# A change to a kernel

A Trainium2 kernel in Tile. Each change is traced through the code before it is run; then its result is given, and at the end why.

## The inputs

From the reference program:

~~~python
D_MODEL = 2048
BATCH = 1
SEQ = 256
DEPTH = 1
EPS = 1e-6
SSD_WIDTH = D_MODEL // 2
SSD_HEAD_DIM = 64
SSD_HEADS = SSD_WIDTH // SSD_HEAD_DIM
SSD_GROUPS = 2
SSD_STATE = 128
SSD_CONV = 4
SSD_CHUNK = 128
ATT_WIDTH = D_MODEL - SSD_WIDTH
ATT_HEAD_DIM = 128
ATT_HEADS = ATT_WIDTH // ATT_HEAD_DIM
ATT_KV_HEADS = 4
IDX_HEADS = 16
IDX_HEAD_DIM = 64
IDX_TOPK_MAX = 256
Q_BLOCK = 128
D_FF = 4 * D_MODEL
MIX_WIDTH = SSD_WIDTH + ATT_WIDTH
DT_COL_SCALE = 0.1
N_Z = SSD_WIDTH
N_BC = SSD_GROUPS * SSD_STATE
CONV_CH = SSD_WIDTH + 2 * N_BC
N_DT = SSD_HEADS
N_Q = ATT_HEADS * ATT_HEAD_DIM
N_KV = ATT_KV_HEADS * ATT_HEAD_DIM
N_QI = IDX_HEADS * IDX_HEAD_DIM
N_KI = IDX_HEAD_DIM
N_WI = IDX_HEADS
IN_SIZES = (N_Z, CONV_CH, N_DT, N_Q, N_KV, N_KV, N_QI, N_KI, N_WI)
IN_WIDTH = N_Z + CONV_CH + N_DT + N_Q + 2 * N_KV + N_QI + N_KI + N_WI
kernel_name = "hymba_ssd_dsa_hybrid"
_drawn_inputs = setup_inputs
def setup_inputs(seed: int = 0) -> dict:
    key = jax.random.key(seed)
    ks = jax.random.split(key, 20)
    f32 = jnp.float32
    nrm = lambda k, shape, s: jax.random.normal(k, shape, f32) * s
    gain = lambda k, shape: 1.0 + 0.02 * jax.random.normal(k, shape, f32)
    x = jax.random.normal(ks[0], (BATCH, SEQ, D_MODEL), f32)
    col_scale = jnp.ones((IN_WIDTH,), f32).at[N_Z + CONV_CH:N_Z + CONV_CH + N_DT].set(DT_COL_SCALE)
    w_in = nrm(ks[1], (DEPTH, D_MODEL, IN_WIDTH), D_MODEL ** -0.5) * col_scale
    conv_w = nrm(ks[2], (DEPTH, SSD_CONV, CONV_CH), SSD_CONV ** -0.5)
    conv_b = nrm(ks[3], (DEPTH, CONV_CH), 0.01)
    u = jax.random.uniform(ks[4], (DEPTH, SSD_HEADS), f32)
    dt0 = jnp.exp(u * (jnp.log(0.1) - jnp.log(0.001)) + jnp.log(0.001))
    dt_bias = dt0 + jnp.log(-jnp.expm1(-dt0))
    a_log = jnp.log(jax.random.uniform(ks[5], (DEPTH, SSD_HEADS), f32, 1.0, 16.0))
    d_skip = 1.0 + 0.1 * jax.random.normal(ks[6], (DEPTH, SSD_HEADS), f32)
    return {
        "x": x,
        "g_mix": gain(ks[7], (DEPTH, D_MODEL)),
        "w_in": w_in,
        "conv_w": conv_w,
        "conv_b": conv_b,
        "dt_bias": dt_bias,
        "a_log": a_log,
        "d_skip": d_skip,
        "g_ssd": gain(ks[8], (DEPTH, SSD_WIDTH)),
        "g_q": gain(ks[9], (DEPTH, ATT_HEAD_DIM)),
        "g_k": gain(ks[10], (DEPTH, ATT_HEAD_DIM)),
        "g_kidx": gain(ks[11], (DEPTH, IDX_HEAD_DIM)),
        "w_out": nrm(ks[12], (DEPTH, MIX_WIDTH, D_MODEL), MIX_WIDTH ** -0.5),
        "g_mlp": gain(ks[13], (DEPTH, D_MODEL)),
        "w_up": nrm(ks[14], (DEPTH, D_MODEL, D_FF), D_MODEL ** -0.5),
        "w_down": nrm(ks[15], (DEPTH, D_FF, D_MODEL), D_FF ** -0.5),
    }
def setup_inputs(seed=0):
    import zlib
    import numpy as np
    out = dict(_drawn_inputs(seed))
    spreads = {}
    factors = {'conv_b': 7.509, 'g_ssd': 4.752, 'g_q': 8.0, 'g_k': 8.0, 'g_kidx': 4.74, 'g_mlp': 3.415}
    for name, (base, spread) in spreads.items():
        noise = np.random.default_rng([zlib.crc32(name.encode()), seed]).standard_normal(out[name].shape)
        drawn = base * np.exp(spread * noise) if base else spread * noise
        out[name] = __import__('jax').numpy.asarray(drawn.astype(out[name].dtype))
    for name, factor in factors.items():
        out[name] = (out[name] * factor).astype(out[name].dtype)
    return out
~~~

## The kernel

This version passes the check below. Parts that the changes do not touch are left out, as marked.

~~~python
from contextlib import ExitStack
import numpy as np
import concourse.bass as bass
import concourse.tile as tile
from concourse import mybir
from concourse._compat import with_exitstack
F32 = mybir.dt.float32
F32R = mybir.dt.float32r
I32 = mybir.dt.int32
AF = mybir.ActivationFunctionType
OP = mybir.AluOpType
AX = mybir.AxisListType
P = 128
D = 2048
T = 256
NB = T // P
KT = D // P
DFF = 8192
EPS = 1e-6
NEG = -3.0e38
TAKEN = -3.4e38
MASKED = -1.0e30
TOPK = 64
HP = 600
WARM = 9
WB = 5
RB = 4
SPARE = 64
SHIFT = 16
SHIFT_W = 32
RUN = 4
STEP = 16
CUTS = {(0, 0): 320, (2, 1): 144, (4, 0): 160, (6, 1): 160, (8, 0): 160}
FIRST_W = 32
Z0, XBC0, DT0, Q0, K0, V0, QI0, KI0, WI0, END = (
    0, 1024, 2560, 2576, 3600, 4112, 4624, 5648, 5712, 5728)
M0W = 304
IN_BLOCKS = [
    ("k", [(K0, V0)]),
    ("m0", [(KI0, END), (DT0, Q0), (V0, V0 + 208)]),
    ("qi", [(QI0, KI0)]),
# ... lines 42 to 48 left out
PAIRED = ("qi", "xbc")
VC = {}
# ... lines 51 to 54 left out
NVC = _at
VR = {}
# ... lines 57 to 60 left out
NVR = _at
@with_exitstack
def hymba_kernel(ctx: ExitStack, tc: tile.TileContext, xn, xt, w_in, w_out, w_up, w_down, vcol, vrow, out):
    nc = tc.nc
    ctx.enter_context(tc.manual_schedule(engines={nc.tensor.engine}))
    keep = ctx.enter_context(tc.tile_pool(name="keep", bufs=1))
    wts = ctx.enter_context(tc.tile_pool(name="wts", bufs=1))
    small = ctx.enter_context(tc.tile_pool(name="small", bufs=2))
    ps = ctx.enter_context(tc.tile_pool(name="ps", bufs=4, space=bass.MemoryType.PSUM))
    mid_stack = ExitStack()
    mid = mid_stack.enter_context(tc.tile_pool(name="mid", bufs=1))
    u4 = dict(tag="u4", bufs=6)
    u2 = dict(tag="u2", bufs=6)
    Y = dict(k=20, q=8, cb=11, pv=3, gate0=10, gate1=7, res=3, rr=16, conv=9, sc=2, dec=3, y=3)
    tasks = []
    done = set()
    def advance(t):
        try:
            t[1] = next(t[0])
        except StopIteration:
            tasks.remove(t)
            done.add(t[2])
    def spawn(task, name):
        tasks.append([task, 0, name])
        advance(tasks[-1])
    def step():
        for t in list(tasks):
            if isinstance(t[1], int) and t[1] > 0:
                t[1] -= 1
            elif not isinstance(t[1], str) or t[1] in done:
                advance(t)
    def need(name):
        while name not in done:
            step()
    def vcp(name, i=0):
        return vc[:, VC[name] + i:VC[name] + i + 1]
    def operands(src, n, load=None, shift=0, parts=2):
        pitch = (n + 63) // 64 * 64
        with tc.high_priority(offset=HP):
            raw = wts.tile([P, parts, pitch], F32, name="raw", tag="raw", bufs=RB)
            both = wts.tile([P, 2 * parts * pitch + SPARE], F32R, name="w2", tag="w2", bufs=WB)
            hi, lo = (both[:, shift + i * parts * pitch:shift + (i + 1) * parts * pitch]
                      .rearrange("p (k c) -> p k c", k=parts)[:, :, :n] for i in range(2))
            src = src.rearrange("p (k c) -> p k c", k=parts)
            step = parts if load is None else 1
            for i in range(0, parts, step):
                s = slice(i, i + step)
                nc.sync.dma_start(raw[:, s, :n], src[:, s])
                if load is not None:
                    load()
                nc.scalar.copy(hi[:, s], raw[:, s, :n])
                nc.vector.tensor_tensor(lo[:, s], raw[:, s, :n], hi[:, s].bitcast(F32), op=OP.subtract)
        return hi, lo
    other = []
    def interrupted(kind):
        yes = any(o != kind for o in other)
        other.clear()
        return yes
    def mp(name):
        other.append(name)
        return ps.tile([P, 512], F32, name=name, tag="mid")
    def accumulator():
        return ps.tile([P, 512], F32, name="acc", tag="acc")
    def walk(a):
        return a.rearrange("p (c k i) -> p k c i", k=STEP // RUN, i=RUN)
    def product(src, n, left, load=None, tail=None, cuts={(0, 0): 320}):
        acc = [accumulator(), accumulator()]
        last = KT if tail is None else KT - 4
        if not interrupted("product") or n != 512:
            cuts = {}
        def part(kt, out, b, wh, wl, new=False):
            s = slice(b * P, (b + 1) * P)
            ah, al = left(kt)
            go = walk if out.shape[-1] == n else (lambda a: a)
            at = [0, cuts[kt, b], n] if (kt, b) in cuts else [0, out.shape[-1]]
            for i, j in zip(at, at[1:]):
                nc.tensor.matmul(go(out[:, i:j]), ah[:, s], go(wh[:, i:j]), start=(new or kt == 0) and i == 0, stop=False,
                                 skip_group_check=True)
            nc.tensor.matmul(go(out), al[:, s], go(wh), start=False, stop=False, skip_group_check=True)
            nc.tensor.matmul(go(out), ah[:, s], go(wl), start=False, stop=(kt == KT - 1), skip_group_check=True)
        kept = []
        for kt in range(KT):
            if kt % 2 == 0:
                hi, lo = operands(src[kt // 2], n, load, SHIFT)
            wh, wl = hi[:, kt % 2], lo[:, kt % 2]
            if kt < last:
                for b in range(NB):
                    part(kt, acc[b][:, :n], b, wh, wl)
            else:
                kept.append((kt, wh, wl))
            step()
        if tail is not None:
            for kt, wh, wl in kept:
                part(kt, acc[0], 0, wh, wl)
            tail(0, slice(0, n), acc[0], True)
            c = slice(0, n // 2)
            for kt, wh, wl in kept:
                part(kt, acc[1][:, c], 1, wh[:, c], wl[:, c])
            tail(1, c, acc[1][:, c], True)
            c = slice(n // 2, n)
            tail(1, c, acc[1][:, c], False)
            rest = mp("acc_t")[:, c]
            for i, (kt, wh, wl) in enumerate(kept):
                part(kt, rest, 1, wh[:, c], wl[:, c], i == 0)
            tail(1, c, rest, True)
        other.append("product")
        return acc
    def product_t(src, right):
        acc = accumulator().rearrange("p (c t) -> p c t", c=2)
        for i in range(4):
            hi, lo = operands(src[i], 1024, shift=SHIFT, parts=1)
            c = i % 2
            for k in range(8):
                kt = 8 * (i // 2) + k
                x = right(kt)
                s = slice(k * P, (k + 1) * P)
                todo = [(hi, 0, 0, T), (lo, 0, 0, T), (hi, 0, T, T)]
                if interrupted("narrow"):
                    todo[:1] = [(hi, 0, 0, P), (hi, P, P, T - P)]
                for j, (w, at, fr, n) in enumerate(todo):
                    nc.tensor.matmul(acc[:, c, at:at + n], w[:, 0, s], x[:, fr:fr + n], start=(i + k + j == 0),
                                     stop=(i >= 2 and k == 7 and j == len(todo) - 1), skip_group_check=True)
                if k % 4 == 3:
                    step()
        other.append("narrow")
        return acc
    def product_w(src, right):
        acc = [accumulator(), accumulator()]
        for i in range(4):
            hi, lo = operands(src[i], 1024, shift=SHIFT_W, parts=1)
            out = acc[i % 2]
            for k in range(8):
                x = right(8 * (i // 2) + k)
                s = slice(k * P, (k + 1) * P)
                todo = [(hi, 0, 2 * T), (lo, 0, T)]
                if interrupted("wide"):
                    todo[:1] = [(hi, 0, FIRST_W), (hi, FIRST_W, 2 * T - FIRST_W)]
                for j, (w, at, n) in enumerate(todo):
                    nc.tensor.matmul(walk(out[:, at:at + n]), w[:, 0, s], walk(x[:, at:at + n]),
                                     start=(i < 2 and k + j == 0), stop=(i >= 2 and k == 7 and j == len(todo) - 1),
                                     skip_group_check=True)
                if k % 4 == 3:
                    step()
        other.append("wide")
        return acc
    ones = keep.tile([P, P], F32, name="ones")
    nc.gpsimd.memset(ones, 1.0)
    warm = small.tile([P, 1], F32, name="warm")
    nc.scalar.activation(warm, ones[:, :1], AF.Exp)
    pt = ps.tile([P, 512], F32, name="ps_w", tag="mid")
    for i in range(WARM):
        nc.tensor.matmul(pt[:, :P], ones, ones, start=True, stop=True)
    vc = keep.tile([P, NVC], F32, name="vc")
    keep.tile([P, 48], F32, name="gap0")
    hx = keep.tile([P, KT, 2 * T], F32R, name="hx")
    keep.tile([P, 16], F32, name="gap1")
    room = keep.tile([P, 4096], F32, name="room", tag="xr")
    x_done = []
    n_done = []
    ss1 = keep.tile([P, NB, 4], F32, name="ss1")
    def load_x():
        kt = len(x_done)
        if kt % 2 == 0:
            x_done.append(mid.tile([P, 2, T], F32, name="xT", **u4))
            nc.sync.dma_start(x_done[-1], xt[:, kt:kt + 2, :])
        else:
            x_done.append(x_done[-1])
        xT = x_done[-1][:, kt % 2, :]
        if kt == 0:
            nc.scalar.dma_start(vc, vcol)
        nc.scalar.activation(hx[:, kt, :T], xT, AF.Copy, scale=vcp("g_mix", kt))
        nc.vector.scalar_tensor_tensor(hx[:, kt, T:], xT, vcp("g_mix", kt), hx[:, kt, :T].bitcast(F32),
                                       op0=OP.mult, op1=OP.subtract)
    def load_n():
        n_done.append(None)
        if len(n_done) % 2 == 0 and len(n_done) <= 8:
            j = len(n_done) // 2 - 1
            t = mid.tile([P, NB, 512], F32, name="xrow", **u4)
            nc.sync.dma_start(t, xn[:, :, 512 * j:512 * j + 512])
            for b in range(NB):
                nc.scalar.activation(t[:, b, :], t[:, b, :], AF.Square, accum_out=ss1[:, b, j:j + 1])
    def h_left(kt):
        return hx[:, kt, :T], hx[:, kt, T:]
    in_off = {}
    off = 0
    for name, cols in IN_BLOCKS:
        n = sum(b - a for a, b in cols)
        in_off[name] = (off, n)
        off += n * D
    def in_block(name, load=None):
        o, n = in_off[name]
        src = w_in[o:o + n * D].rearrange("(g p c) -> g p c", g=8, p=P)
        return product(src, n, h_left, load)
    def in_pair(name, i):
        o = in_off[name][0] + i * 256 * D
        return product_t(w_in[o:o + 256 * D].rearrange("(h p c) -> h p c", h=4, p=P), lambda kt: hx[:, kt, :])
    first_of_all = tc.high_priority()
    first_of_all.__enter__()
    jp = keep.tile([P, P], I32, name="jp")
    nc.gpsimd.iota(jp, pattern=[[1, P]], base=0, channel_multiplier=-1)
    ident = keep.tile([P, P], F32, name="ident")
    nc.vector.tensor_scalar(ident, jp, 0.0, None, op0=OP.is_equal)
    le = keep.tile([P, P], F32, name="le")
    nc.vector.tensor_scalar(le, jp, 0.0, None, op0=OP.is_ge)
    gt = keep.tile([P, P], F32, name="gt")
    nc.vector.tensor_scalar(gt, jp, 0.0, None, op0=OP.is_lt)
    gtr = keep.tile([P, P], F32R, name="gtr")
    nc.vector.tensor_copy(gtr, gt)
    neg = keep.tile([P, T], F32, name="neg")
# ... lines 270 to 272 left out
    def rsqrt(dst, src, scale, name, v=nc.vector):
        shape = list(src.shape)
        h = small.tile(shape, F32, name=f"rx_{name}", tag="rx")
        v.tensor_scalar(h, src, 0.5 * scale, 0.5 * EPS, op0=OP.mult, op1=OP.add)
        y = small.tile(shape, I32, name=f"ry_{name}", tag="ry")
        v.tensor_scalar(y, h.bitcast(I32), -0.5, float(0x5F3759DF - (1 << 22) - (1 << 31)), op0=OP.mult, op1=OP.add)
        yf = y.bitcast(F32)
        t = small.tile(shape, F32, name=f"rt_{name}", tag="rt")
        for it in range(3):
            v.tensor_tensor(t, yf, yf, op=OP.mult)
            v.tensor_tensor(t, t, h, op=OP.mult)
            v.tensor_scalar(t, t, 1.5, None, op0=OP.subtract)
            v.tensor_tensor(dst if it == 2 else yf, t, yf, op=OP.mult)
    rstd = keep.tile([P, NB], F32, name="rstd")
    rrow = mid.tile([P, T], F32, name="rrow")
    vr = keep.tile([P, 48], F32, name="vr")
    def stats():
        nc.sync.dma_start(vr, vrow)
        sst1 = small.tile([P, NB], F32, name="sst1", tag="sst1")
        nc.vector.tensor_reduce(out=sst1, in_=ss1, axis=AX.X, op=OP.add)
        rsqrt(rstd, sst1, 1.0 / D, "x", nc.vector)
        done.add("rstd")
        dg = mid.tile([P, NB, P], F32, name="dg", **u2)
        for b in range(NB):
            nc.vector.tensor_scalar(dg[:, b, :], ident, rstd[:, b:b + 1], None, op0=OP.mult)
        yield Y["rr"]
        pt = mp("ps_r")
        for b in range(NB):
            nc.tensor.matmul(pt[:, b * P:(b + 1) * P], ones, dg[:, b, :], start=True, stop=True)
        nc.scalar.copy(rrow, pt[:, :T])
    def evac(dst, src, b):
        nc.scalar.activation(dst, src, AF.Copy, scale=rstd[:, b:b + 1])
    xdt = room[:, :2048].rearrange("p (c x) -> p c x", c=NB)
    v = room[:, 2048:3072].rearrange("p (c x) -> p c x", c=NB)
    kT = room[:, 3072:].rearrange("p (h k) -> p h k", h=4)
    def transposes(src, n, name):
        pt = mp(f"pt_{name}")
        for i in range(n):
            nc.tensor.transpose(pt[:, i * P:(i + 1) * P], src[:, i * P:(i + 1) * P], ident)
        return pt
    def head_norm(acc, dst, gain, name):
        if name[0] != "k":
            yield "rstd"
        s4 = small.tile([P, NB, 4], F32, name="s4", tag="s4")
        r4 = small.tile([P, NB, 4], F32, name="r4", tag="r4")
        src = []
        for b in range(NB):
            t = mid.tile([P, 512], F32, name="qn", **u2)
            src.append(t)
            if name[0] == "k":
                nc.scalar.copy(t, acc[b])
            else:
                evac(t, acc[b], b)
            sq = mid.tile([P, 512], F32, name="sq", **u2)
            nc.scalar.activation(sq, t, AF.Square)
            nc.vector.tensor_reduce(out=s4[:, b, :], in_=sq.rearrange("p (h d) -> p h d", h=4), axis=AX.X, op=OP.add)
        if name[0] == "k":
            yield "rstd"
# ... lines 331 to 335 left out
        for b in range(NB):
            s3 = src[b].rearrange("p (h d) -> p h d", h=4)
            nc.vector.tensor_tensor(s3, s3, r4[:, b, :, None].to_broadcast([P, 4, P]), op=OP.mult)
        yield Y[name[0]]
# ... lines 340 to 343 left out
    sm = [mid.tile([P, 96], F32, name=f"sm{b}") for b in range(NB)]
    kss = keep.tile([P, NB], F32, name="kss")
    krs = keep.tile([P, NB], F32, name="krs")
    kih = mid.tile([P, T], F32R, name="kih")
    kil = mid.tile([P, 2, T], F32R, name="kil")
    qis = []
    wis = mid.tile([P, NB, 16], F32, name="wis")
    def index_keys():
        for b in range(NB):
            j = small.tile([P, 64], F32, name="kj", tag="kj")
# ... lines 354 to 356 left out
        for b in range(NB):
            kd.append(mid.tile([P, 2, 64], F32, name=f"kd{b}", **u2))
# ... lines 359 to 371 left out
    def index_queries(acc):
        st = mid.tile([P, 4, T], F32R, name="qis", **u4)
        qis.append(st)
        s4 = st.rearrange("p (c r) t -> p c r t", r=2)
        for i in range(2):
            s, o = slice(64 * i, 64 * i + 64), slice(64 - 64 * i, 128 - 64 * i)
            nc.scalar.copy(s4[s, :, i, :], acc[s])
            nc.vector.tensor_tensor(s4[o, :, i, :], acc[s], s4[s, :, i, :].bitcast(F32), op=OP.subtract)
    def row(n, w=16):
        return vr[:, VR[n]:VR[n] + w]
    dt = mid.tile([P, NB, 16], F32, name="dt")
    adt = mid.tile([P, NB, 16], F32, name="adt")
    adh = mid.tile([P, NB, 16], F32R, name="adh")
    adl = mid.tile([P, NB, 16], F32R, name="adl")
    dst_ = mid.tile([P, 16], F32, name="dstate")
    eac = mid.tile([P, 16], F32, name="eac")
    def rates():
        ea = mid.tile([P, 16], F32, name="ea")
        nc.scalar.activation(ea, row("a_log"), AF.Exp)
        e = mid.tile([P, NB, 16], F32, name="sp_e")
        for b in range(NB):
            nc.vector.tensor_tensor(dt[:, b, :], sm[b][:, 80:96], row("dt_bias"), op=OP.add)
        na = mid.tile([P, NB, 16], F32, name="sp_a")
        nc.vector.scalar_tensor_tensor(na, dt, -1.0, dt, op0=OP.mult, op1=OP.max)
        nc.scalar.activation(e, na, AF.Exp, scale=-1.0)
        s = mid.tile([P, NB, 16], F32, name="sp_s")
# ... lines 398 to 400 left out
        u = mid.tile([P, NB, 16], F32, name="sp_u")
        nc.vector.tensor_tensor(u, s, s, op=OP.mult)
        pl = mid.tile([P, NB, 16], F32, name="sp_p")
# ... lines 404 to 419 left out
    amask = mid.tile([P, NB, T], F32, name="amask")
    def choose(b):
        nk = (b + 1) * P
        sc = mid.tile([P, T], F32, name=f"sc{b}", tag="sc", bufs=2)
        first = True
        for g in range(4):
# ... lines 426 to 430 left out
            for r in range(2):
                rl = mid.tile([P, 2, T], F32, name="rl", **u2)
# ... lines 433 to 441 left out
        for it in range(TOPK // 8):
            m8 = small.tile([P, 8], F32, name="m8", tag="m8")
# ... lines 444 to 448 left out
    def index():
        yield "index_keys"
        yield 5
        yield from choose(0)
        yield from choose(1)
    xs = mid.tile([P, NB, 1024], F32, name="xs")
    bc = mid.tile([P, 4, T], F32, name="bc")
    hd = lambda t: t.rearrange("p (h d) -> p h d", d=64)
    def conv(acc, i):
        pad = mid.tile([P, 2, T + 3], F32, name="pad", tag="pad", bufs=2)
        nc.gpsimd.memset(pad[:, :, :3], 0.0)
        nc.vector.tensor_tensor(pad[:, :, 3:], acc, rrow[:, None, :].to_broadcast([P, 2, T]), op=OP.mult)
        o = mid.tile([P, 2, T], F32, name="xc", **u2) if i < 4 else bc[:, 2 * (i - 4):2 * (i - 4) + 2, :]
# ... lines 462 to 479 left out
    bn = mid.tile([P, T], F32, name="bn")
    cbm = mid.tile([P, NB, 2, P], F32, name="cbm")
    def inputs():
        yield "conv3"
        xdd[0] = mid.tile([P, 1024], F32, name="xdd", **u4)
        nc.vector.tensor_tensor(hd(xdd[0]), hd(xdt[:, 0, :]), dst_[:, :, None].to_broadcast([P, 16, 64]), op=OP.mult)
    def states():
# ... lines 487 to 501 left out
        state = mid.tile([P, 1024], F32, name="state", **u4)
# ... lines 503 to 508 left out
    def ssd(c, g):
        m = []
        for q in range(2):
            h0 = 8 * g + 4 * q
            vvs = []
            for a in (adh, adl):
                vvs.append(mid.tile([P, 4, P], F32R, name="vv", tag="vv", bufs=4))
# ... lines 516 to 521 left out
            mt = mid.tile([P, 4, P], F32, name="mt", **u2)
# ... lines 523 to 531 left out
        half = xs[:, c, 512 * g:512 * g + 512]
        nc.vector.tensor_tensor(half, half, pt, op=OP.add)
        if c == 1:
            pt = mp("ps_yo")
            nc.tensor.matmul(pt, bc[:, 2 + g, P:], xdd[1][:, 512 * g:512 * g + 512], start=True, stop=True)
            t = mid.tile([P, 512], F32, name="yo", **u2)
# ... lines 538 to 540 left out
    def ssd_all():
        yield "states"
        yield 2
        for g in range(2):
            for c in range(NB):
                yield from ssd(c, g)
            done.add(f"ssd{g}")
    yah = mid.tile([P, 8, T], F32R, name="yah")
    yal = mid.tile([P, 8, T], F32R, name="yal")
    def split(hi, lo, k0, b, pt):
        p3 = pt.rearrange("p (k t) -> p k t", k=4)
        s = slice(b * P, (b + 1) * P)
        nc.scalar.copy(hi[:, k0:k0 + 4, s], p3)
        nc.vector.tensor_tensor(lo[:, k0:k0 + 4, s], p3, hi[:, k0:k0 + 4, s].bitcast(F32), op=OP.subtract)
    def attend(hp, b, qT):
        nk = (b + 1) * P
        L = mid.tile([P, 4, T], F32, name=f"L{b}", **u4)
        mx = small.tile([P, 4], F32, name="mx", tag="mx")
        sm4 = small.tile([P, 4], F32, name="sm4", tag="sm4")
        for r in range(2):
            pt = mp(f"ps_l{b}").rearrange("p (r k) -> p r k", r=2)
            for i in range(2):
                nc.tensor.matmul(pt[:, i, :nk], qT[:, 2 * r + i, :], kT[:, 2 * hp + r, :nk], start=True, stop=True)
            nc.vector.scalar_tensor_tensor(L[:, 2 * r:2 * r + 2, :nk], pt[:, :, :nk], float(P) ** -0.5,
                                           amask[:, b, None, :nk].to_broadcast([P, 2, nk]),
                                           op0=OP.mult, op1=OP.add)
        nc.vector.tensor_reduce(out=mx, in_=L[:, :, :nk], axis=AX.X, op=OP.max)
        nc.vector.tensor_scalar(mx, mx, -1.0, None, op0=OP.mult)
        for h in range(4):
# ... lines 570 to 575 left out
        for kb in range(b + 1):
            t = mid.tile([P, 512], F32, name=f"pT{b}{kb}", **u2)
            pt = mp(f"ps_pt{b}")
            for i in range(4):
                nc.tensor.transpose(pt[:, i * P:(i + 1) * P], L[:, i, kb * P:(kb + 1) * P], ident)
            nc.scalar.copy(t, pt)
            pT.append(t)
        yield Y["pv"]
        pt = mp(f"ps_o{b}")
        for r in range(2):
            hk = 2 * hp + r
            for kb in range(b + 1):
                nc.tensor.matmul(pt[:, r * T:(r + 1) * T], v[:, kb, hk * P:(hk + 1) * P],
                                 pT[kb][:, r * T:(r + 1) * T], start=(kb == 0), stop=(kb == b))
        split(yah, yal, 4 * hp, b, pt)
    def attention(hp, acc):
        q = [mid.tile([P, 4, P], F32, name=f"qT{hp}{b}", tag="qT", bufs=3) for b in range(NB)]
        yield from head_norm(acc, q, vcp("g_q"), f"q{hp}")
        yield "k"
        yield "index"
        yield 2
        for b in (1, 0):
            spawn(attend(hp, b, q[b]), f"att{hp}{b}")
            yield 3
    def split_rows(rows, hi, lo, k0, gain):
        for k in range(0, 4, 2):
            pt = mp("ps_sr").rearrange("p (k t) -> p k t", k=2)
            for i in range(2):
                for b in range(NB):
                    nc.tensor.transpose(pt[:, i, b * P:(b + 1) * P], rows[b][:, (k + i) * P:(k + i + 1) * P], ident)
            for i in range(2):
                kt = k0 + k + i
                nc.scalar.activation(hi[:, kt, :], pt[:, i, :], AF.Copy, scale=gain(kt))
                nc.vector.scalar_tensor_tensor(lo[:, kt, :], pt[:, i, :], gain(kt), hi[:, kt, :].bitcast(F32),
                                               op0=OP.mult, op1=OP.subtract)
            yield 0
    ys = {}
    def gate(g, acc):
        s2 = small.tile([P, NB], F32, name="s2", tag="s2")
        r2 = small.tile([P, NB], F32, name="r2", tag="r2")
        zs = []
        for b in range(NB):
            zs.append(mid.tile([P, 512], F32, name="zs", **u2))
# ... lines 619 to 621 left out
        for b in range(NB):
            nc.vector.tensor_tensor(rows[b], rows[b], zs[b], op=OP.mult)
            j = mid.tile([P, 512], F32, name="zj", **u2)
            nc.scalar.activation(j, rows[b], AF.Square, accum_out=s2[:, b:b + 1])
        rsqrt(r2, s2, 1.0 / 512, f"z{g}", nc.vector)
        hi = mid.tile([P, 4, T], F32R, name="ysh", **u4)
        lo = mid.tile([P, 4, T], F32R, name="ysl", **u4)
        ys[g] = hi, lo
        for b in range(NB):
            nc.scalar.activation(rows[b], rows[b], AF.Copy, scale=r2[:, b:b + 1])
        yield Y[f"gate{g}"]
        yield from split_rows(rows, hi, lo, 0, lambda kt: vcp("g_ssd", 4 * g + kt))
    xr = []
    x2x = []
    def run():
        acc = in_block("k", load_x)
        spawn(head_norm(acc, [kT[:, :, b * P:(b + 1) * P] for b in range(NB)], vcp("g_k"), "k"), "k")
        acc = in_block("m0", load_n)
        spawn(stats(), "stats")
        for b in range(NB):
            evac(sm[b], acc[b][:, :96], b)
            evac(v[:, b, :208], acc[b][:, 96:M0W], b)
        spawn(index_keys(), "index_keys")
        spawn(rates(), "rates")
# ... lines 646 to 654 left out
        acc = in_block("m1")
        for b in range(NB):
            evac(v[:, b, 208:], acc[b][:, :M0W], b)
        spawn(ssd_all(), "ssd")
        spawn(attention(0, in_block("q0")), "att0")
# ... lines 660 to 666 left out
        xr = keep.tile([P, NB, D], F32, name="xr", tag="xr")
        for j in range(4):
            nc.sync.dma_start(xr[:, :, 512 * j:512 * j + 512], xn[:, :, 512 * j:512 * j + 512])
        def y_left(kt):
            if kt < 8:
                return yah[:, kt, :], yal[:, kt, :]
            need(f"gate{kt // 4 - 2}")
            hi, lo = ys[kt // 4 - 2]
            return hi[:, kt % 4, :], lo[:, kt % 4, :]
        ss2 = keep.tile([P, NB, 4], F32, name="ss2")
        box = []
        def residual(j, acc):
            rows = [xr[:, b, 512 * j:512 * j + 512] for b in range(NB)]
            for b in range(NB):
                nc.vector.tensor_tensor(rows[b], rows[b], acc[b], op=OP.add)
            yield Y["res"] if j < 3 else 1
            if not box:
                box.append(keep.tile([P, KT, 2 * T], F32R, name="x2x", tag="hx"))
            yield from split_rows(rows, box[0][:, :, :T], box[0][:, :, T:], 4 * j, lambda kt: vcp("g_mlp", kt))
            for b in range(NB):
                junk = mid.tile([P, 512], F32, name="junk2", **u2)
                nc.scalar.activation(junk, rows[b], AF.Square, accum_out=ss2[:, b, j:j + 1])
        for j in range(4):
            spawn(residual(j, product(w_out[j], 512, y_left)), f"res{j}")
        return xr, box, ss2
    xr, box, ss2 = run()
    def x2(kt):
        if kt >= KT - 4:
            need("res3")
        return box[0][:, kt, :]
    first = product_w(w_up[0], x2)
    while tasks:
        step()
    sst = keep.tile([P, NB], F32, name="sst")
    rs2 = keep.tile([P, NB], F32, name="rs2")
    rs4 = keep.tile([P, NB], F32, name="rs4")
    nc.vector.tensor_reduce(out=sst, in_=ss2, axis=AX.X, op=OP.add)
    rsqrt(rs2, sst, 1.0 / D, "x2")
    nc.vector.tensor_tensor(rs4, rs2, rs2, op=OP.mult)
    mid_stack.close()
    mlp = ctx.enter_context(tc.tile_pool(name="mlp", bufs=2))
    def up(q):
        uh = mlp.tile([P, KT, T], F32R, name="uh")
        ul = mlp.tile([P, KT, T], F32R, name="ul")
        for j in range(8):
            r = mlp.tile([P, 2, T], F32, name="r")
            for c, acc in enumerate(first if q + j == 0 else product_w(w_up[8 * q + j], x2)):
                nc.scalar.copy(r[:, c], acc[:, T:])
                nc.vector.tensor_tensor(r[:, c], r[:, c], acc[:, :T], op=OP.add)
            nc.vector.scalar_tensor_tensor(r, r, 0.0, r, op0=OP.max, op1=OP.mult)
            s = slice(2 * j, 2 * j + 2)
            nc.scalar.copy(uh[:, s, :], r)
            nc.vector.tensor_tensor(ul[:, s, :], r, uh[:, s, :].bitcast(F32), op=OP.subtract)
        return uh, ul
    def down(q, u):
        for j in range(4):
            def add(b, c, acc, store):
                c = slice(512 * j + c.start, 512 * j + c.stop)
                nc.vector.scalar_tensor_tensor(xr[:, b, c], acc, rs4[:, b:b + 1], xr[:, b, c], op0=OP.mult, op1=OP.add)
                if q == 3 and store:
                    nc.sync.dma_start(out[b * P:(b + 1) * P, c], xr[:, b, c])
            end = q == 3 and j == 3
            acc = product(w_down[4 * q + j], 512, lambda kt: (u[0][:, kt, :], u[1][:, kt, :]), tail=add if end else None,
                          cuts=CUTS)
            for b in range(0 if end else NB):
                add(b, slice(0, 512), acc[b], True)
    u = [up(0)]
    for q in range(1, 4):
        u.append(up(q))
        down(q - 1, u[q - 1])
    down(3, u[3])
def _tiles(w, n):
    m = w.shape[1] // n
    return np.ascontiguousarray(w.reshape(8, 2, P, m, n).transpose(3, 0, 2, 1, 4)).reshape(m, 8, P, 2 * n)
def _pairs(w):
    m = w.shape[1] // 256
    return np.ascontiguousarray(w.reshape(2, 8, P, m, 2, P).transpose(3, 0, 4, 2, 1, 5)).reshape(m, 4, P, 1024)
def kernel(x, g_mix, w_in, conv_w, conv_b, dt_bias, a_log, d_skip, g_ssd, g_q, g_k, g_kidx, w_out, g_mlp,
           w_up, w_down):
    import concourse.bacc as bacc
    from concourse.bass_utils import run_bass_kernel_spmd as run
    a = {k: np.asarray(v) for k, v in locals().items() if k in _NAMES}
    x2 = a["x"].reshape(T, D)
    wi = a["w_in"][0]
    wo = a["w_out"][0]
    order = np.r_[1024:2048, 0:1024]
    wd = a["w_down"][0]
    arrays = {
        "xn": np.ascontiguousarray(x2.reshape(NB, P, D).transpose(1, 0, 2)),
        "xt": np.ascontiguousarray(x2.T.reshape(KT, P, T).transpose(1, 0, 2)),
        "w_in": np.concatenate([
            (_pairs(wi[:, cols[0][0]:cols[0][1]]) if name in PAIRED else
             _tiles(np.concatenate([wi[:, s:e] for s, e in cols], axis=1), sum(e - s for s, e in cols))).ravel()
            for name, cols in IN_BLOCKS]),
        "w_out": _tiles(wo[order], 512),
        "w_up": _pairs(a["w_up"][0]),
        "w_down": np.concatenate([_tiles(wd[q * D:(q + 1) * D], 512) for q in range(4)]),
        "vcol": np.ascontiguousarray(np.concatenate([
            a["g_mix"][0].reshape(16, P), a["conv_w"][0].reshape(48, P), a["conv_b"][0].reshape(12, P),
            a["g_ssd"][0].reshape(8, P), a["g_mlp"][0].reshape(16, P), a["g_q"], a["g_k"], np.concatenate([a["g_kidx"], a["g_kidx"]], axis=1)]).T),
        "vrow": np.ascontiguousarray(np.broadcast_to(np.concatenate([
            a["dt_bias"][0], a["a_log"][0], a["d_skip"][0]]), (P, NVR))),
    }
    nc = bacc.Bacc("TRN2", target_bir_lowering=False, num_devices=1)
    args = {k: nc.dram_tensor(f"in_{k}", v.shape, F32, kind="ExternalInput").ap() for k, v in arrays.items()}
    out = nc.dram_tensor("out_y", (T, D), F32, kind="ExternalOutput").ap()
    with tile.TileContext(nc) as tc:
        hymba_kernel(tc, out=out, **args)
    r = run(nc, [{f"in_{k}": v for k, v in arrays.items()}], core_ids=[0])
    return r.results[0]["out_y"].reshape(1, T, D)
_NAMES = ("x", "g_mix", "w_in", "conv_w", "conv_b", "dt_bias", "a_log", "d_skip", "g_ssd", "g_q", "g_k", "g_kidx",
          "w_out", "g_mlp", "w_up", "w_down")
~~~

## The check

Each version is built for the chip and then run in the instruction-level simulator with its race detector on. The run must end, and the outputs must be finite and agree with the reference within bounds. A version can fail by a data race, a semaphore race, a deadlock, NaN or inf, wrong values, a read of memory that it has not written, or a refusal by the build. The simulator fills memory that was never written with NaN and refuses most reads of bytes that still belong to an earlier tile. Tile gives a tile its slot at its first write; tiles of one tag take their slots in the order in which the code first writes them, while other ready work may be reordered; a deadlock over slots is found when the kernel is built.

## Change 1, to the kernel above

~~~diff
--- before.py
+++ after.py
@@ -30,8 +30,12 @@
 SHIFT_W = 32
 RUN = 4
 STEP = 16
-CUTS = {(0, 0): 320, (2, 1): 144, (4, 0): 160, (6, 1): 160, (8, 0): 160}
+CUTS = {0: 320, 5: 144, 8: 160, 13: 160, 16: 160}
 FIRST_W = 32
+PARTS = (0, 12, 22, 32)
+SEVEN = ({2, 4, 6, 8}, {2, 4, 6}, {2, 4, 6})
+A11, A21, A12, A22 = range(4)
+S3, S1, S2, S4 = 1, 4, 5, 6
 Z0, XBC0, DT0, Q0, K0, V0, QI0, KI0, WI0, END = (
     0, 1024, 2560, 2576, 3600, 4112, 4624, 5648, 5712, 5728)
 M0W = 304
@@ -119,52 +123,33 @@
     def mp(name):
         other.append(name)
         return ps.tile([P, 512], F32, name=name, tag="mid")
-    def accumulator():
-        return ps.tile([P, 512], F32, name="acc", tag="acc")
+    def accumulator(tag="acc"):
+        return ps.tile([P, 512], F32, name="acc", tag=tag)
     def walk(a):
         return a.rearrange("p (c k i) -> p k c i", k=STEP // RUN, i=RUN)
-    def product(src, n, left, load=None, tail=None, cuts={(0, 0): 320}):
+    def product(src, n, left, load=None):
         acc = [accumulator(), accumulator()]
-        last = KT if tail is None else KT - 4
-        if not interrupted("product") or n != 512:
-            cuts = {}
-        def part(kt, out, b, wh, wl, new=False):
-            s = slice(b * P, (b + 1) * P)
-            ah, al = left(kt)
-            go = walk if out.shape[-1] == n else (lambda a: a)
-            at = [0, cuts[kt, b], n] if (kt, b) in cuts else [0, out.shape[-1]]
-            for i, j in zip(at, at[1:]):
-                nc.tensor.matmul(go(out[:, i:j]), ah[:, s], go(wh[:, i:j]), start=(new or kt == 0) and i == 0, stop=False,
-                                 skip_group_check=True)
-            nc.tensor.matmul(go(out), al[:, s], go(wh), start=False, stop=False, skip_group_check=True)
-            nc.tensor.matmul(go(out), ah[:, s], go(wl), start=False, stop=(kt == KT - 1), skip_group_check=True)
-        kept = []
+        cut = interrupted("product") and n == 512
         for kt in range(KT):
             if kt % 2 == 0:
                 hi, lo = operands(src[kt // 2], n, load, SHIFT)
             wh, wl = hi[:, kt % 2], lo[:, kt % 2]
-            if kt < last:
-                for b in range(NB):
-                    part(kt, acc[b][:, :n], b, wh, wl)
-            else:
-                kept.append((kt, wh, wl))
+            ah, al = left(kt)
+            for b in range(NB):
+                s = slice(b * P, (b + 1) * P)
+                three(acc[b][:, :n], ah[:, s], al[:, s], wh, wl, kt == 0, kt == KT - 1,
+                      320 if cut and kt == b == 0 else None)
             step()
-        if tail is not None:
-            for kt, wh, wl in kept:
-                part(kt, acc[0], 0, wh, wl)
-            tail(0, slice(0, n), acc[0], True)
-            c = slice(0, n // 2)
-            for kt, wh, wl in kept:
-                part(kt, acc[1][:, c], 1, wh[:, c], wl[:, c])
-            tail(1, c, acc[1][:, c], True)
-            c = slice(n // 2, n)
-            tail(1, c, acc[1][:, c], False)
-            rest = mp("acc_t")[:, c]
-            for i, (kt, wh, wl) in enumerate(kept):
-                part(kt, rest, 1, wh[:, c], wl[:, c], i == 0)
-            tail(1, c, rest, True)
         other.append("product")
         return acc
+    def three(out, ah, al, wh, wl, first, last, cut=None):
+        go = walk if out.shape[-1] % 64 == 0 and out.shape[-1] != 256 or out.shape[-1] == M0W else (lambda a: a)
+        at = [0, cut, out.shape[-1]] if cut else [0, out.shape[-1]]
+        for i, j in zip(at, at[1:]):
+            nc.tensor.matmul(go(out[:, i:j]), ah, go(wh[:, i:j]), start=first and i == 0, stop=False,
+                             skip_group_check=True)
+        nc.tensor.matmul(go(out), al, go(wh), start=False, stop=False, skip_group_check=True)
+        nc.tensor.matmul(go(out), ah, go(wl), start=False, stop=last, skip_group_check=True)
     def product_t(src, right):
         acc = accumulator().rearrange("p (c t) -> p c t", c=2)
         for i in range(4):
@@ -184,8 +169,8 @@
                     step()
         other.append("narrow")
         return acc
-    def product_w(src, right):
-        acc = [accumulator(), accumulator()]
+    def product_w(src, right, tag="acc"):
+        acc = [accumulator(tag), accumulator(tag)]
         for i in range(4):
             hi, lo = operands(src[i], 1024, shift=SHIFT_W, parts=1)
             out = acc[i % 2]
@@ -705,39 +690,141 @@
     nc.vector.tensor_tensor(rs4, rs2, rs2, op=OP.mult)
     mid_stack.close()
     mlp = ctx.enter_context(tc.tile_pool(name="mlp", bufs=2))
-    def up(q):
-        uh = mlp.tile([P, KT, T], F32R, name="uh")
-        ul = mlp.tile([P, KT, T], F32R, name="ul")
-        for j in range(8):
-            r = mlp.tile([P, 2, T], F32, name="r")
-            for c, acc in enumerate(first if q + j == 0 else product_w(w_up[8 * q + j], x2)):
+    def up(h, tag):
+        u = []
+        for j in range(PARTS[h + 1] - PARTS[h]):
+            n = 7 if j in SEVEN[h] else 4
+            full = mlp.tile([P, 7, P], F32, name="r")
+            r = full[:, :4].rearrange("p (c b) t -> p c (b t)", c=2)
+            for c, acc in enumerate(first if h + j == 0 else product_w(w_up[PARTS[h] + j], x2, tag)):
                 nc.scalar.copy(r[:, c], acc[:, T:])
                 nc.vector.tensor_tensor(r[:, c], r[:, c], acc[:, :T], op=OP.add)
             nc.vector.scalar_tensor_tensor(r, r, 0.0, r, op0=OP.max, op1=OP.mult)
-            s = slice(2 * j, 2 * j + 2)
-            nc.scalar.copy(uh[:, s, :], r)
-            nc.vector.tensor_tensor(ul[:, s, :], r, uh[:, s, :].bitcast(F32), op=OP.subtract)
-        return uh, ul
-    def down(q, u):
-        for j in range(4):
-            def add(b, c, acc, store):
-                c = slice(512 * j + c.start, 512 * j + c.stop)
-                nc.vector.scalar_tensor_tensor(xr[:, b, c], acc, rs4[:, b:b + 1], xr[:, b, c], op0=OP.mult, op1=OP.add)
-                if q == 3 and store:
+            if n == 7:
+                for o, x, y, op in ((S1, A21, A22, OP.add), (S2, S1, A11, OP.subtract), (S3, A11, A21, OP.subtract),
+                                    (S4, A12, S2, OP.subtract)):
+                    nc.vector.tensor_tensor(full[:, o], full[:, x], full[:, y], op=op)
+            shape = [P, 7 if j in SEVEN[0] else 4, P]
+            uh = mlp.tile(shape, F32R, name="uh", tag=f"uh{j}", bufs=1)
+            ul = mlp.tile(shape, F32R, name="ul", tag=f"ul{j}", bufs=1)
+            nc.scalar.copy(uh[:, :n], full[:, :n])
+            nc.vector.tensor_tensor(ul[:, :n], full[:, :n], uh[:, :n].bitcast(F32), op=OP.subtract)
+            u.append((uh, ul))
+        return u
+    def weights(j, g, seven):
+        if not seven:
+            ops = [operands(w_down[2 * j + c, g], 512, shift=SHIFT) for c in range(2)]
+            return [[(ops[c][0][:, k], ops[c][1][:, k]) for c in range(2)] for k in range(2)]
+        with tc.high_priority(offset=HP):
+            raws = []
+            for c in range(2):
+                raws.append(wts.tile([P, 2, 512], F32, name="raw", tag="raw", bufs=RB))
+                nc.sync.dma_start(raws[c], w_down[2 * j + c, g].rearrange("p (k c) -> p k c", k=2))
+            both = mlp.tile([P, 2 * 3 * 512 + SPARE], F32R, name="wt")
+            th, tl = (both[:, SHIFT + i * 1536:SHIFT + (i + 1) * 1536].rearrange("p (k c) -> p k c", k=3) for i in range(2))
+            t = tl.bitcast(F32)
+            nc.gpsimd.tensor_tensor(t[:, 0], raws[1][:, 1], raws[1][:, 0], op=OP.subtract)
+            nc.gpsimd.tensor_tensor(raws[1][:, 0], raws[1][:, 0], raws[0][:, 0], op=OP.subtract)
+            nc.gpsimd.tensor_tensor(t[:, 1], raws[1][:, 1], raws[1][:, 0], op=OP.subtract)
+            nc.gpsimd.tensor_tensor(t[:, 2], raws[0][:, 1], t[:, 1], op=OP.subtract)
+            ops = []
+            for raw in raws:
+                w2 = wts.tile([P, 2 * 2 * 512 + SPARE], F32R, name="w2", tag="w2", bufs=WB)
+                hi, lo = (w2[:, SHIFT + i * 1024:SHIFT + (i + 1) * 1024].rearrange("p (k c) -> p k c", k=2) for i in range(2))
+                nc.scalar.copy(hi, raw)
+                nc.vector.tensor_tensor(lo, raw, hi.bitcast(F32), op=OP.subtract)
+                ops.append((hi, lo))
+            nc.scalar.copy(th, t)
+            nc.vector.tensor_tensor(tl, t, th.bitcast(F32), op=OP.subtract)
+        pick = lambda o, k: (o[0][:, k], o[1][:, k])
+        (b11, b21), (t1, b22) = ([pick(o, k) for k in range(2)] for o in ops)
+        t3, t2, t4 = (pick((th, tl), k) for k in range(3))
+        return b11, b21, b22, t1, t2, t3, t4
+    def down(h, u, tags):
+        pairs = len(u)
+        marked = SEVEN[h]
+        for j in range(2):
+            end = h == 2 and j == 1
+            outs = [accumulator(tags[j]) for _ in range(4)]
+            acc = [outs[:2], outs[2:]]
+            cut = CUTS if interrupted("down") else {}
+            count = [0]
+            def go(out, left, slot, w, first, last=False):
+                three(out, left[0][:, slot], left[1][:, slot], *w, first, last, cut.get(count[0]))
+                count[0] += 1
+            def add(b, c, src, store=False):
+                c = slice(1024 * j + c.start, 1024 * j + c.stop)
+                nc.vector.scalar_tensor_tensor(xr[:, b, c], src, rs4[:, b:b + 1], xr[:, b, c], op0=OP.mult, op1=OP.add)
+                if store:
                     nc.sync.dma_start(out[b * P:(b + 1) * P, c], xr[:, b, c])
-            end = q == 3 and j == 3
-            acc = product(w_down[4 * q + j], 512, lambda kt: (u[0][:, kt, :], u[1][:, kt, :]), tail=add if end else None,
-                          cuts=CUTS)
-            for b in range(0 if end else NB):
-                add(b, slice(0, 512), acc[b], True)
-    u = [up(0)]
-    for q in range(1, 4):
-        u.append(up(q))
-        down(q - 1, u[q - 1])
-    down(3, u[3])
+            half = [slice(0, 512), slice(512, 1024)]
+            ps7 = None
+            kept = []
+            for g in range(pairs):
+                seven = g in marked
+                w = weights(j, PARTS[h] + g, seven)
+                if seven:
+                    b11, b21, b22, t1, t2, t3, t4 = w
+                    new = ps7 is None
+                    if new:
+                        ps7 = [accumulator(tags[1 - j]) for _ in range(4)]
+                    p1, p5, p6, p7 = ps7
+                    done = g == max(marked)
+                    go(p1, u[g], A11, b11, new, done)
+                    go(acc[0][0], u[g], A12, b21, False)
+                    go(acc[0][1], u[g], S4, b22, False)
+                    go(p5, u[g], S1, t1, new, done)
+                    go(p7, u[g], S3, t3, new, done)
+                    go(p6, u[g], S2, t2, new, done)
+                    go(acc[1][0], u[g], A22, t4, False)
+                    if done:
+                        s1 = mlp.tile([P, 512], F32, name="s1")
+                        nc.scalar.copy(s1, p1)
+                        add(0, half[0], p1)
+                        nc.vector.tensor_tensor(s1, s1, p6, op=OP.add)
+                        s2 = mlp.tile([P, 512], F32, name="s2")
+                        nc.vector.tensor_tensor(s2, s1, p7, op=OP.add)
+                        add(1, half[0], s2)
+                        nc.vector.tensor_tensor(s1, s1, p5, op=OP.add)
+                        add(0, half[1], s1)
+                        nc.vector.tensor_tensor(s2, s2, p5, op=OP.add)
+                        add(1, half[1], s2)
+                elif end and g >= pairs - 2:
+                    kept.append((u[g], w))
+                else:
+                    for k in range(2):
+                        for c in range(2):
+                            for b in range(NB):
+                                go(acc[b][c], u[g], 2 * k + b, w[k][c], g + k == 0, g == pairs - 1 and k == 1)
+            if not end:
+                for c in range(2):
+                    for b in range(NB):
+                        add(b, half[c], acc[b][c])
+                other.append("down")
+                continue
+            for b, c in ((0, 0), (1, 0), (0, 1)):
+                for left, w in kept:
+                    for k in range(2):
+                        go(acc[b][c], left, 2 * k + b, w[k][c], False, left is u[-1] and k == 1)
+                add(b, half[c], acc[b][c], True)
+            c = slice(0, 256)
+            for left, w in kept:
+                for k in range(2):
+                    go(acc[1][1][:, c], left, 2 * k + 1, [x[:, c] for x in w[k][1]], False, left is u[-1] and k == 1)
+            add(1, slice(512, 768), acc[1][1][:, c], True)
+            c = slice(256, 512)
+            add(1, slice(768, 1024), acc[1][1][:, c])
+            rest = accumulator(tags[0])[:, c]
+            for i, (left, w) in enumerate(kept):
+                for k in range(2):
+                    go(rest, left, 2 * k + 1, [x[:, c] for x in w[k][1]], i + k == 0, left is u[-1] and k == 1)
+            add(1, slice(768, 1024), rest, True)
+    for h, (tag, tags) in enumerate((("acc", ("mid", "acc")), ("mid", ("acc", "mid")), ("acc", ("mid", "acc")))):
+        down(h, up(h, tag), tags)
 def _tiles(w, n):
     m = w.shape[1] // n
-    return np.ascontiguousarray(w.reshape(8, 2, P, m, n).transpose(3, 0, 2, 1, 4)).reshape(m, 8, P, 2 * n)
+    g = w.shape[0] // 256
+    return np.ascontiguousarray(w.reshape(g, 2, P, m, n).transpose(3, 0, 2, 1, 4)).reshape(m, g, P, 2 * n)
 def _pairs(w):
     m = w.shape[1] // 256
     return np.ascontiguousarray(w.reshape(2, 8, P, m, 2, P).transpose(3, 0, 4, 2, 1, 5)).reshape(m, 4, P, 1024)
@@ -760,7 +847,7 @@
             for name, cols in IN_BLOCKS]),
         "w_out": _tiles(wo[order], 512),
         "w_up": _pairs(a["w_up"][0]),
-        "w_down": np.concatenate([_tiles(wd[q * D:(q + 1) * D], 512) for q in range(4)]),
+        "w_down": _tiles(wd, 512),
         "vcol": np.ascontiguousarray(np.concatenate([
             a["g_mix"][0].reshape(16, P), a["conv_w"][0].reshape(48, P), a["conv_b"][0].reshape(12, P),
             a["g_ssd"][0].reshape(8, P), a["g_mlp"][0].reshape(16, P), a["g_q"], a["g_k"], np.concatenate([a["g_kidx"], a["g_kidx"]], axis=1)]).T),
~~~

### Trace

1. Hunks in order.
 - Constants: `CUTS` is keyed by a count of `go` calls; `PARTS`, `SEVEN` and block indices are new.
 - `accumulator(tag)` chooses between PSUM tags "acc" and "mid". `product` loses its tail, and `three` holds its three matmuls. `product_w` takes a tag.
 - `up(h, tag)`: pool `mlp` gets "r" `[P,7,P]` and tags `uh{j}`/`ul{j}` with bufs=1.
 - `weights`: tags raw and w2, plus a new mlp tile "wt"; GpSimd subtracts.
 - `down`: four accumulators, four product banks, "s1"/"s2", and a split ending.
 - `_tiles` counts its groups, and `w_down` is tiled whole.

2. Host layout. `g = w.shape[0] // 256` is 8 for 2048 rows, as before. For `wd` it is 32, and m = 4, giving `(4, 32, 128, 1024)`. `w_down[2 * j + c, g]` takes columns 512(2j+c) and rows 256g+128k. `PARTS[h] + g` runs 0..11, 12..21, 22..31, so all 32 groups are covered, and `w_up[PARTS[h] + j]` names the same hidden rows. The contraction lines up.

3. Is the seven-product algebra right? `full[:, :4]` viewed as `(c b) t` puts (k half c, row block b) in slot 2c+b: A11=0, A21=1, A12=2, A22=3. The ops run S1=A21+A22 (slot 4), S2=S1−A11 (5), S3=A11−A21 over slot 1, S4=A12−S2 (6). A21 is last needed by S3 itself.
 On the weights, `raws[c][:, k]` holds B(k,c). t0=B22−B12=T3; `raws[1][:,0]` becomes B12−B11=T1; t1=B22−T1=T2; t2=B21−T2, the negated T4. The picks give `b11, b21`, `t1, b22` and `t3, t2, t4`, as stored.
 Outputs: C11 gets p1 + A12·b21. C12 gets p1+p6+p5 + S4·b22. C21 gets p1+p6+p7 + A22·t4, the plus sign matching the negated T4. C22 gets p1+p6+p7+p5. All four are the Winograd forms.

4. Accumulation flags. g=0 is in no `SEVEN` set, so k=0 opens each `acc[b][c]` with start. When cut at 320, only `i == 0` carries start; the second piece finds cleared bits and overwrites, which agrees with the Trainium skill's PSUM page. ps7 opens at g=2 and stops at 8 or 6. The last group, 11 or 9, is a normal one and closes the accumulators. In the ending, `kept` holds g=8 and 9, and `rest` opens with `i + k == 0`. Each open group has its own 2 KiB tile.

5. Access patterns. `walk` needs multiples of 16: pieces 320/192, 144/368 and 160/352 all are, and 304 is 19·16. Slices of 256 use the identity form and match on both operands. GpSimd reads and writes only SBUF (`raws`, `t`). VectorE adds take one PSUM input each: `s1`+p6, `s1`+p7 and so on, and `add` has src in PSUM with `xr` in SBUF. These are legal.

6. PSUM slots: can the tags starve? There are two tags of 4, hence 8 banks. For h=0, `up` uses "acc" in pairs. Then j=0 takes 4 "mid" for outs and 4 "acc" for ps7. At j=1 the outs want "acc", whose ps7 was read by the combine after g=8, and ps7 wants "mid", whose outs the closing adds read. Each reader depends only on matmuls earlier in PE order. At h=2, j=1 `rest` takes "mid" after ps7's combine at g=6. No cycle appears.

7. SBUF slots: a normal group needs 2 w2 tiles and a seven group needs 2 w2 plus one "wt". The ending keeps 4 w2, within `WB = 5`. `raw` uses 2 of 4. `uh{j}` with bufs=1 is rewritten in `up(1)` after `down(0)` finished its reads in program order. Slot demand alone gives no deadlock.

8. Space. Old `mlp`: uh and ul 16384·2 each, r 2048·2, in all 69632 bytes per partition. New:
 - r: 7·512·2 = 7168.
 - uh and ul: j = 2, 4, 6, 8 at 3584, eight others at 2048, so 14336+16384 = 30720 each, 61440 together.
 - wt: (3072+64)·4·2 = 25088.
 - s1 and s2: 2048·2 each, 8192.
 Sum 101888, a growth of 32256.

9. Does that fit beside the pools still open?
 - wts: raw 4·4096 = 16384; w2 5·2112·4 = 42240; sum 58624.
 - keep: hx 32768, xr/room 16384, ones 512, vc 103·4 = 412, gap0 192, gap1 64, five `[P,P]` tiles 2560, neg 1024, vr 192, ss1 and ss2 64, the six `[P,NB]` tiles 48; sum 54220.
 - small: kj 512; rx, ry, rt about 192; s4 and r4 128; the others about 184; roughly 1016.
 Total 101888 + 58624 + 54220 + 1016 = 215748. The Trainium skill's SBUF page gives 224 KiB active less a 16 KiB descriptor scratch, about 208 KiB = 212992. The excess is about 2756 bytes.

10. Is the limit misread, or is some tile counted twice? Taking only the largest: hx + xr 49152, wts 58624 and mlp 101888 make 209664, leaving 3328. The five `[P,P]` tiles, ones, neg and vc alone need 4508. So `small` and rounding do not decide it, and omitted lines could only add tiles. No counted tag in `keep` is released before `mlp` opens: only `mid_stack.close()` returns space, and `x2x` and `xr` already share tags "hx" and "xr".

11. Cross-check on the earlier phase, with `mid` in place of `mlp`. u4 24576, u2 12288, xs 8192, vv 8192, yah and yal 16384, qT 6144, pad 4144, bc 4096, kil, amask, sc and cbm 8192, rrow, kih and bn 3072, sm 768, the small rate tiles and wis about 1472: 97520 from printed lines. With 113860 for the other pools that is 211380, just under 212992. The passing code is thus consistent with that limit, and the new `mlp` is 4368 bytes larger than the printed `mid`. Unprinted `mid` tiles might raise the earlier sum; the printed lines cannot show by how much.

12. Weighing. Algebra, flags, indices and slot order close. The space sum does not: allocating `mlp` exceeds the usable partition by about 2.7 KB, which would be met at build before any instruction runs. The remaining doubt is the exact usable limit. The forecast is a build refusal for lack of SBUF space.

Verdict before the run: the build refuses it (chance of passing: 27 in 100).

### Result

The version was refused by the build.

~~~text
ValueError: Not enough space for pool "mlp" with 99.5 kb per partition, max_allocated=0 in MemoryType.SB. There was 96.25 kb per partition left
  Pool allocated at kernel.py:692
  line 861, in kernel: hymba_kernel(tc, out=out, **args)
~~~

## Trying a fix

Steps 8, 9 and 12 found it: 99.5 kb is 101888; 96.25 kb is 98560, so the excess is 3328, not 2756. Single "s1"/"s2" buffers release 4096 without constraining prefetch. Separately, the closing `add` at h=2, j=0 never stores output columns 0 to 1023; it must.

~~~diff
--- before.py
+++ after.py
@@ -779,9 +779,9 @@
                     go(acc[1][0], u[g], A22, t4, False)
                     if done:
-                        s1 = mlp.tile([P, 512], F32, name="s1")
+                        s1 = mlp.tile([P, 512], F32, name="s1", tag="s1", bufs=1)
                         nc.scalar.copy(s1, p1)
                         add(0, half[0], p1)
                         nc.vector.tensor_tensor(s1, s1, p6, op=OP.add)
-                        s2 = mlp.tile([P, 512], F32, name="s2")
+                        s2 = mlp.tile([P, 512], F32, name="s2", tag="s2", bufs=1)
                         nc.vector.tensor_tensor(s2, s1, p7, op=OP.add)
                         add(1, half[0], s2)
@@ -800,5 +800,5 @@
                 for c in range(2):
                     for b in range(NB):
-                        add(b, half[c], acc[b][c])
+                        add(b, half[c], acc[b][c], h == 2)
                 other.append("down")
                 continue
~~~

The pool falls to 97792 bytes, 95.5 kb, below 96.25 kb. Each `s1` and `s2` is fully read by the combine before the next half writes it, so one slot forms no cycle. The four new stores follow the last additions to columns 0 to 1023, completing the output. Remaining risk lies in the untested seven-product numerics and in slot order among "raw", "w2" and "wt", both of which trace cleanly. Chance of passing: 83 in 100.

The patched version was refused by the build.

~~~text
DOES NOT COMPILE: [INTERNAL_ERROR] [NCC_INLA001] Unhandled exception with message: === BIR verification failed ===
Reason: Instruction output is consumed by FP32r matmult I-5329 but is not rounded to FP32r
Instruction: I-5300
Opcode: TensorTensor
Instruction Source: (TensorTensor: I-5300)Source Kernel "kernel:"File "kernel.py",line 726
Output index: 0
Argument AP:
Access Pattern: [[3136,128],[1,512]]
Offset: 1552
Memory Location: {wt_5299}@SB<0,199392>(128x12544)#Internal DebugInfo: <wt_5299||[128, 3136]>
[cut]
~~~

### A second try, on top of the first

The first fault is gone: the build got past pool allocation, and a hidden one shows. Line 726 is `t[:, 0]`, GpSimd's subtraction. The offset 1552 is SHIFT plus 1536, the start of `tl` in "wt". Through `t = tl.bitcast(F32)`, three unrounded FP32 differences are written into bytes that an FP32r matmul later reads; the rounded in-place write by VectorE does not satisfy the verifier. The message names one write and is cut, but `t[:, 1]` and `t[:, 2]` have the same slip. A repair needs a separate FP32 tile, so that `th` and `tl` are written only with rounded output. It takes 3·512·4 = 6144 bytes, and 98560 − 97792 leaves 768. Holding one "wt" releases 12544; writing the subtractions as F32R instead would discard the low parts.

~~~diff
--- before.py
+++ after.py
@@ -721,7 +721,7 @@
                 raws.append(wts.tile([P, 2, 512], F32, name="raw", tag="raw", bufs=RB))
                 nc.sync.dma_start(raws[c], w_down[2 * j + c, g].rearrange("p (k c) -> p k c", k=2))
-            both = mlp.tile([P, 2 * 3 * 512 + SPARE], F32R, name="wt")
+            both = mlp.tile([P, 2 * 3 * 512 + SPARE], F32R, name="wt", tag="wt", bufs=1)
             th, tl = (both[:, SHIFT + i * 1536:SHIFT + (i + 1) * 1536].rearrange("p (k c) -> p k c", k=3) for i in range(2))
-            t = tl.bitcast(F32)
+            t = mlp.tile([P, 3, 512], F32, name="td", tag="td", bufs=1)
             nc.gpsimd.tensor_tensor(t[:, 0], raws[1][:, 1], raws[1][:, 0], op=OP.subtract)
             nc.gpsimd.tensor_tensor(raws[1][:, 0], raws[1][:, 0], raws[0][:, 0], op=OP.subtract)
~~~

Every printed write into "wt" now has F32R output, as "w2", `uh` and `ul` already have, so the verifier's objection should end. The pool becomes 97792 − 12544 + 6144 = 91392 bytes. One "wt" and one "td" make a seven-product group wait for the previous one's matmuls and split, all earlier in TensorE order, so no cycle forms. The remaining risk is a fault only the simulator can show, such as a race or accuracy of the seven-product sums. Chance of passing: 84 in 100.

The patched version passed the check.

The run confirms the patched version in the simulator only, not on a chip. The patch cures the faults; no hunk, the added stores included, was tested alone. It gives up the second "wt" buffer, and with that the single `s1` and `s2` are no longer needed: 91392 + 4096 = 95488 fits. The last forecast's "all earlier in TensorE order" is false of the split, which ScalarE and VectorE do.

## Why change 1 failed

A pool reserves every slot of every tag, and by the first message that whole reservation must fit what the open pools leave. The first kernel's `mlp` had three tags, 69632 bytes in all, so it fitted.

Two more faults lay behind this one.

- By the second message, a TensorTensor whose output an FP32r matmul consumes must itself write rounded FP32r; a later rounded write over the same bytes does not excuse an earlier plain one. Before the change, `operands` kept plain values in `raw` and wrote `hi` and `lo` once each, as F32R.
- Each output column needs a store after its last addition. Before the change, `add(b, slice(0, 512), acc[b], True)` stored the first three column blocks in `down(3, u[3])`, and the tail stored the fourth. The change made the argument default to `store=False`, and the closing loop did not pass it.

On a chip. The build refuses this version, so no program exists and nothing reaches a chip.

The trace in hindsight. Steps 8 and 9 decided it, and step 8's sum holds exactly. Step 9's "The excess is about 2756 bytes" and step 12's "about 2.7 KB" are low by 572 bytes: the older pools and the limit together differ by that much from the trace's figures. The refusal settles step 12's doubt in outcome only: the message gives the room left for `mlp`, not the limit of a partition. Lines left out, and the size of `small`, made the total partly an estimate.

The trace missed two further defects. Step 5's "These are legal" is wrong of GpSimd's writes to `t`: it asked which memory they touch, not whether a matmul operand is rounded, and the second build refused the first of them. Its "`add` has src in PSUM" also overlooks the combine's `s1` and `s2`, which lie in SBUF; no fault came of that. Step 12's claim that the algebra, flags, indices and slot order close says nothing of stores, and columns 0 to 1023 never reached `out`. No run showed that one by itself; the patched version passes `h == 2`, and its outputs agree with the reference.

To carry over. When a change adds tags or buffers to a pool, or enlarges its tiles, add up every tag's largest tile times its bufs and compare it with what the pools still open leave, in bytes where the margin is a few KiB. Then keep plain FP32 scratch out of the tiles that FP32r matmuls read, and check that each output column is still stored.
